# A change to a kernel

A Trainium2 kernel in raw Bass. Each change is traced through the code before it is run; then its result is given, and at the end why.

## The inputs

From the reference program:

~~~python
D_MODEL = 1024
BATCH = 1
SEQ = 256
DEPTH = 1
RET_HEADS = 8
RET_DK = 64
RET_DV = 128
RET_CHUNK = 128
ROPE_BASE = 10000.0
SB_HEADS = 8
SB_DH = 64
SB_BLOCK = 128
PEER_HEADS = 8
N_KEYS = 128
N_EXPERTS = N_KEYS * N_KEYS
PEER_TOPK = 16
PEER_DKEY = 256
PEER_CHUNK = 128
EPS = 1e-6
RET_QK = RET_HEADS * RET_DK
RET_V = RET_HEADS * RET_DV
SB_W = SB_HEADS * SB_DH
IN_SIZES = (RET_QK, RET_QK, RET_V, RET_V, SB_W, SB_W, SB_W, D_MODEL, D_MODEL)
IN_WIDTH = sum(IN_SIZES)
DEPTH_2 = 2
CHUNK = 64
N_MIXERS = 2
N_A_LAYERS = (DEPTH_2 + 1) // 2
N_B_LAYERS = DEPTH_2 // 2
SGU_CHUNK = 2 * CHUNK
SGU_HALF = D_MODEL
SGU_GROUPS = 16
SGU_GROUP_DIM = SGU_HALF // SGU_GROUPS
RWKV_HEAD_DIM = 64
RWKV_HEADS = D_MODEL // RWKV_HEAD_DIM
DECAY_LORA = 64
AAA_LORA = 64
GATE_LORA = 160
GN_EPS = 64e-5
N_SHIFT_MIX = 6
FFN_DIM = 2816
CONV_WIDTH = 3
RMS_EPS = 1e-6
_drawn_inputs = setup_inputs
def setup_inputs(seed=0):
    out = dict(first_inputs(seed))
    for name, value in second_inputs(seed + 1).items():
        if name != "x":
            out[name + "_2"] = value
    return out
def setup_inputs(seed=0):
    import zlib
    import numpy as np
    out = dict(_drawn_inputs(seed))
    spreads = {}
    factors = {'ret_k_norm': 2.995,
     'ret_group_norm': 2.78,
     'sb_q_norm': 3.978,
     'sb_k_norm': 4.257,
     'sgu_b_in_2': 3.666,
     'sgu_g_v_2': 5.213,
     'rwkv_w1_2': 8.0,
     'rwkv_w2_2': 8.0,
     'rwkv_a0_2': 3.331,
     'rwkv_a1_2': 8.0,
     'rwkv_a2_2': 8.0,
     'rwkv_k_k_2': 3.266,
     'rwkv_ln_w_2': 3.01,
     'rwkv_ln_b_2': 7.784,
     'ffn_conv_b_2': 3.216}
    for name, (base, spread) in spreads.items():
        noise = np.random.default_rng([zlib.crc32(name.encode()), seed]).standard_normal(out[name].shape)
        drawn = base * np.exp(spread * noise) if base else spread * noise
        out[name] = __import__('jax').numpy.asarray(drawn.astype(out[name].dtype))
    for name, factor in factors.items():
        out[name] = (out[name] * factor).astype(out[name].dtype)
    return out
~~~

## The kernel

This version passes the check below. Parts that the changes do not touch are left out, as marked.

~~~python
import numpy as np
import concourse.bass as bass
from concourse import mybir
P = 128
D = 1024
KT = D // P
SEQ = 256
TC = SEQ // P
HEADS = 8
DK = 64
DV = 128
N_KEYS = 128
# ... lines 13 to 16 left out
RCH = 64
NRC = SEQ // RCH
PAIRS = 8
# ... lines 20 to 30 left out
RQ, RK, RV, SQ, SK, SV, RG, GA, GB = 0, 512, 1024, 2048, 2560, 3072, 3584, 4608, 5632
PROJ_W = 6656
# ... lines 33 to 44 left out
PARAM_AT = {}
_at = 0
for _n, _w in PARAM_PARTS:
    PARAM_AT[_n] = _at
    _at += _w
PARAM_W = _at
UNIT_W = 2048
RAW_SLOTS = 5
HI_SLOTS = 3
UNIT_PARTS = [("WIN", 26), ("BRET", 4), ("BSB", 2), ("WOUT", 4), ("WQ", 8), ("SV", 4), ("SU", 4), ("WS", 1), ("SOUT", 4),
              ("LORA1", 1), ("K", 4), ("LORA2", 1), ("R", 4), ("GATE1", 1), ("V", 4), ("GATE2", 1), ("WO", 4)]
UNIT_AT = {}
_at = 0
for _n, _w in UNIT_PARTS:
    UNIT_AT[_n] = _at
# ... lines 60 to 64 left out
IN_RING = {}
# ... lines 66 to 68 left out
SLOT_OF = [n % RAW_SLOTS if n < UNIT_AT["LORA1"] else (n - UNIT_AT["LORA1"]) % RAW_SLOTS for n in range(N_UNITS)]
BEFORE = [max([m for m in range(n) if SLOT_OF[m] == SLOT_OF[n]], default=None) for n in range(N_UNITS)]
N_WIN = 13
ROWS_RING = 8
class BankPlan:
    def __init__(self):
        self.uses = [0] * 8
        self.fills = [0] * 8
        self.at = {}
        self.next = 0
        self.held = set()
    def hold(self, names):
        self.held = {self.at[n][0] for n in names}
    def take(self, name, fills=1):
        while self.next in self.held:
            self.next = (self.next + 1) % 8
        b = self.next
        self.next = (b + 1) % 8
# ... lines 87 to 92 left out
        self.eng, self.sem, self.n = eng, sem, 0
# ... lines 94 to 101 left out
def build(nc, d_x, d_const, d_param, d_rows, d_ring, d_k12, d_u, d_v, d_up, d_down, d_brow, d_final, d_out, upto=99):
    plan = BankPlan()
    sems = {}
    def S(name):
        if name not in sems:
            sems[name] = nc.alloc_semaphore(name)
        return sems[name]
# ... lines 109 to 122 left out
    param = keep("param", [PARAM_W])
    K12_AT = at
    k12 = keep("k12", [2, 128])
    X = keep("X", [TC, D])
# ... lines 127 to 129 left out
    XT_AT = at - KT * SEQ
# ... lines 131 to 138 left out
    unit_raw = [view(f"unit_raw{n}", w, [UNIT_W]) for n, w in enumerate(raw_at)]
    unit_lo = [view(f"unit_lo{n}", w, [UNIT_W], F32R) for n, w in enumerate(raw_at)]
    HI_AT = RING_AT + RAW_SLOTS * UNIT_W
    unit_hi = [view(f"unit_hi{n}", HI_AT + UNIT_W * n, [UNIT_W], F32R) for n in range(HI_SLOTS)]
    ARENA_AT = RING_AT + (RAW_SLOTS + HI_SLOTS) * UNIT_W
# ... lines 144 to 158 left out
    proj = view("proj", ARENA_AT, [TC, PROJ_W])
    a = ARENA_AT + TC * PROJ_W
    qkT = view("qkT", a, [4, 4, SEQ])
# ... lines 162 to 164 left out
    Z = view("Z", a, [4, 384])
    a += 2048
    PT = view("PT", EXTRA_AT, [2, 384])
    W = view("W", a, [4, 384])
    a += 1536
    x_hi = view("x_hi", XT_AT, [KT, SEQ], F32R)
    x_lo_attn = view("x_lo_attn", a, [KT, SEQ], F32R)
# ... lines 172 to 174 left out
    sb_hi = view("sb_hi", ARENA_AT + SQ, [4, SEQ], F32R)
# ... lines 176 to 201 left out
    HALF_TILES = N_KEYS // 2
# ... lines 203 to 226 left out
    GROUPS = SEQ // 4
# ... lines 228 to 271 left out
    MIX, SPLIT = [m[0] for m in mixes], list(splits)
# ... lines 273 to 327 left out
    drained = [S(f"bank{b}_drained") for b in range(8)]
    raw_loaded = [S(f"raw{i}_loaded") for i in range(RAW_SLOTS)]
    release = {}
    hi_made = {}
    def wait_loaded(eng, n):
        same = [m for m in range(n + 1) if SLOT_OF[m] == SLOT_OF[n]]
        eng.wait_ge(raw_loaded[SLOT_OF[n]], 16 * sum(2 if m in (UNIT_AT["LORA1"], UNIT_AT["LORA2"]) else 1 for m in same))
    def wait_released(eng, n):
        eng.wait_ge(*release[n])
    def wait_filled(eng, name):
        b, _, fills = plan.at[name]
        eng.wait_ge(filled[b], fills)
        return PS[b]
    def wait_drained(eng, name):
        b, k, _ = plan.at[name]
        eng.wait_ge(drained[b], k + 1)
    def drain(name, ins):
        ins.then_inc(drained[plan.at[name][0]], 1)
# ... lines 346 to 354 left out
    def wait_x(eng, i, c, j):
        if i == 0:
            eng.wait_ge(S(f"x{c}_loaded"), 16)
        elif i % 2:
# ... lines 359 to 364 stand in the diff
        if i in split_by_token:
# ... lines 366 to 372 stand in the diff
        n, w = (4, P) if i in split_by_token else (2, SEQ)
# ... lines 374 to 378 left out
    with nc.Block() as block:
        @block.tensor
        def _(pe):
            mm = nc.tensor.matmul
            def fill(name, fills=1):
                b, k, _ = plan.take(name, fills)
                if k:
                    pe.wait_ge(drained[b], k)
                return PS[b]
            def full(name, ins):
                ins.then_inc(filled[plan.at[name][0]], 1)
            def release_when_filled(n, name):
                b, _, fills = plan.at[name]
                release[n] = (filled[b], fills)
            def parts(n, kt):
                h = SPLIT_UNITS.index(n)
                hi, lo = (w[:, :].rearrange("p (k n) -> p k n", k=kt) for w in (hi_tile(h), unit_lo[SLOT_OF[n]]))
# ... lines 396 to 399 left out
            def transposes_of_tokens(i, c):
                banks = [2 * c, 2 * c + 1] if i in split_by_token else range(4)
                for b in banks:
# ... lines 403 to 408 left out
                    full(("xt", i, b), t)
# ... lines 410 to 412 left out
            halves_done = [0]
# ... lines 414 to 446 stand in the diff
                    hi, lo, wait_hi, wait_lo = parts(n + half, 4)
                    at_ = lambda x, k, c: x[:, 4 * half + k, c * P:(c + 1) * P]
                    wait_hi()
                    if tokens_last and half == halves - 1:
                        for c in range(TC):
                            for k in range(4):
                                mm(outs[c][:, :], at_(x_hi_, k, c), hi[:, k, :], start=half == 0 and k == 0, stop=False)
                                mm(outs[c][:, :], at_(x_lo_, k, c), hi[:, k, :], start=False, stop=False)
                            wait_lo()
                            for k in range(4):
                                t = mm(outs[c][:, :], at_(x_hi_, k, c), lo[:, k, :], start=False, stop=k == 3)
                            full((name, j, c), t)
                            if between and halves == 1 and c == 0:
                                between()
                        release_when_filled(n + half, (name, j, TC - 1))
                        continue
                    for c in range(TC):
                        for k in range(4):
                            if arrived and c == 0:
                                arrived(4 * half + k)
                            mm(outs[c][:, :], at_(x_hi_, k, c), hi[:, k, :], start=half == 0 and k == 0, stop=False)
                            mm(outs[c][:, :], at_(x_lo_, k, c), hi[:, k, :], start=False, stop=False)
                    wait_lo()
                    last_half = half == halves - 1
                    for c in range(TC):
                        for k in range(4):
                            t = mm(outs[c][:, :], at_(x_hi_, k, c), lo[:, k, :], start=False, stop=last_half and k == 3)
                        if last_half:
                            full((name, j, c), t)
                    if last_half:
                        release_when_filled(n + half, (name, j, TC - 1))
                    else:
                        t.then_inc(S("first_half_done"), 1)
                        halves_done[0] += 1
                        release[n + half] = (S("first_half_done"), halves_done[0])
                        if between:
                            between()
            def cols(name, n, b, x_hi_, x_lo_, arrived=None):
                hi, lo, wait_hi, wait_lo = parts(n, KT)
# ... lines 486 to 500 left out
            def first_cols(name, n, x_hi_, x_lo_, i):
                units = [parts(n + b, KT) for b in range(2)]
                outs = [fill((name, b)) for b in range(2)]
# ... lines 504 to 525 left out
            def heads_turned(s):
                for c in range(TC):
                    wait_drained(pe, ("proj", (0, 1, 4, 5)[s], c))
                for g in range(2):
                    o = fill(("qk", s, g))
                    for j in range(4):
                        m, c = 2 * g + j // 2, j % 2
                        at_ = (RQ, RK, SQ, SK)[s] + m * P
# ... lines 534 to 556 left out
            def stick_sums(half):
                pe.wait_ge(S("softplus_ready"), half + 1)
                for h in range(4):
                    o = fill(("cum", 4 * half + h))
                    mm(o[:, 0:256], C("from_on"), SP[:, h, 0:256], start=True, stop=False)
                    mm(o[:, 128:256], C("ones"), SP[:, h, 256:384], start=False, stop=True)
                    full(("cum", 4 * half + h), mm(o[:, 256:384], C("from_on"), SP[:, h, 256:384], start=True, stop=True))
            def stick_values(half):
                wait_drained(pe, ("proj", 6, 1))
                pe.wait_ge(S("stick_w_ready"), half + 1)
                o = fill(("sb", half))
                for h in range(4):
                    r = slice(DK * (h % 2), DK * (h % 2) + DK)
                    at_ = (h // 2) * SEQ
                    v = [proj[:, c, SV + (4 * half + h) * DK:SV + (4 * half + h + 1) * DK] for c in range(TC)]
                    mm(o[r, at_:at_ + SEQ], v[0], W[:, h, 0:SEQ], start=True, stop=False)
                    t = mm(o[r, at_ + P:at_ + SEQ], v[1], W[:, h, SEQ:384], start=False, stop=True)
                full(("sb", half), t)
            def retention_turned(b):
                o = fill(("rt", b))
                for j in range(4):
                    h, c = 2 * b + j // 2, j % 2
                    wait_drained(pe, ("ry", h))
                    t = nc.tensor.transpose(o[:, j * P:(j + 1) * P], Y[:, c, h * DV:(h + 1) * DV], ident)
                full(("rt", b), t)
            def mixed_turned(banks):
                for b in banks:
# ... lines 584 to 588 left out
                    full(("mt", b), t)
            for j in range(N_WIN):
# ... lines 591 to 597 stand in the diff
                    heads_turned(0)
                    heads_turned(1)
# ... lines 600 to 602 left out
                if 8 <= j <= 11:
                    ret_values(2 * j - 16)
                    ret_values(2 * j - 15)
                    plan.hold([("ry", h) for h in range(max(0, 2 * j - 18), 2 * j - 14)])
                if j == N_WIN - 1:
                    plan.hold([])
                if 7 <= j <= 10:
                    ret_scores(2 * j - 14)
                    ret_scores(2 * j - 13)
                if 8 <= j <= 11:
                    plan.hold([("ry", 2 * j - 16), ("ry", 2 * j - 15)])
                if j == 8:
# ... lines 615 to 632 stand in the diff
                wait_drained(pe, ("sb", half))
            rows("yb", UNIT_AT["BSB"], 0, sb_hi, sb_lo, halves=1)
            rows("yb", UNIT_AT["BSB"] + 1, 1, sb_hi, sb_lo, halves=1, tokens_last=True, between=lambda: mixed_turned((0, 1)))
            rows("wo", UNIT_AT["WOUT"], 0, mix_hi, mix_lo, arrived=lambda k: wait_drained(pe, ("mt", k // 2)), between=lambda: mixed_turned((2, 3)))
            rows("wo", UNIT_AT["WOUT"] + 2, 1, mix_hi, mix_lo, tokens_last=True)
            if upto < 3:
                return
            transposes_of_norm(1)
# ... lines 641 to 662 stand in the diff
                for k in range(KT):
# ... lines 664 to 679 left out
            for c in range(TC):
# ... lines 681 to 684 left out
                full(("pk", c), t)
            for i in range(PICK_ROUND, HALF_ROUND):
                hidden_round(i)
            def gate_group(group, q):
                pe.wait_ge(S("onehots_ready"), group + 1)
# ... lines 690 to 695 stand in the diff
            with pe.Fori(HALF_ROUND + 1, N_KEYS // ROWS_RING) as i:
                for q in range(ROWS_RING):
                    gate_group(i * ROWS_RING + (q - HALF_TILES), q)
# ... lines 699 to 759 left out
            def cols_by_parts(name, n, b, x_hi_, x_lo_, hi_arrived, lo_arrived):
                hi, lo, wait_hi, wait_lo = parts(n, KT)
# ... lines 762 to 779 left out
            def feed_forward(l):
# ... lines 781 to 806 left out
                def up(n, s, before):
                    for v in range(2):
                        pe.wait_ge(S(f"up_hi{v}_ready"), n + (base_ + 1))
                        for m in range(2):
# ... lines 811 to 814 left out
                            lo = up_lo[l]
# ... lines 816 to 1073 left out
            def turned(th):
                pe.wait_ge(S("ys_ready"), 2 * th + 2)
                for b in range(2):
                    o = fill(("yt", th, b), 2)
                    ends = [None, None]
                    for j in range(4):
                        for half in range(2):
                            for par in range(2):
                                r = head(par)
                                at_ = j * P + half * RCH
                                ends[par] = mm(o[r, at_:at_ + RCH], ys[r, 2 * th + half, 4 * b + j, :], ident[r, r], start=True, stop=True)
                    full_by_heads(("yt", th, b), ends)
            def out_rows(j, c):
                o = fill(("wo2", j, c))
                for half in range(2):
                    n = UNIT_AT["WO"] + 2 * j + half
                    hi, lo, wait_hi, wait_lo = parts(n, 4)
# ... lines 1091 to 1119 left out
        def _(sp):
            def load(n, free=False):
                if BEFORE[n] is not None and not free:
                    wait_released(sp, BEFORE[n])
                raw, src = unit_raw[SLOT_OF[n]], d_ring[IN_RING[n]]
                if n == UNIT_AT["LORA1"]:
                    for i in range(2):
                        sp.dma_start(lora1[:, 0, :, i, :], src[:, 512 * i:512 * i + 512].rearrange("p (k n) -> p k n", k=KT)).then_inc(raw_loaded[SLOT_OF[n]], 16)
                elif n == UNIT_AT["LORA2"]:
                    for i in range(2):
# ... lines 1130 to 1141 stand in the diff
            last = {1: UNIT_AT["BRET"], 2: UNIT_AT["WQ"]}.get(upto, UNIT_AT["SV"])
            for n in range(3, last):
                load(n)
            if upto >= 3:
# ... lines 1146 to 1148 left out
                for q in range(ROWS_RING):
                    sp.dma_start(rows_raw[q][:, :], d_u[q]).then_inc(S(f"u{q}_loaded"), 16)
                with sp.Fori(1, N_KEYS // ROWS_RING) as i:
                    for q in range(ROWS_RING):
                        sp.wait_ge(S("hidden_filled"), i * ROWS_RING + (q + 1 - ROWS_RING))
                        sp.dma_start(rows_raw[q][:, :], d_u[i * ROWS_RING + q]).then_inc(S(f"u{q}_loaded"), 16)
# ... lines 1155 to 1253 left out
        def _(act):
# ... lines 1255 to 1271 left out
            def hi_of(name, dst, gain=None):
                o = wait_filled(act, name)
                for m in range(2):
                    scale = 1.0 if gain is None else col(gain[0], gain[1] + m)
                    t = A(dst[:, m, :], o[:, m * SEQ:(m + 1) * SEQ], ACT.Copy, scale=scale)
                t.then_inc(S("turned_hi"), 1)
                hi_made[name] = len(hi_made) + 1
            def norm_split(i, gain, banks=range(4)):
                hi = xu_hi if i in (1, 3, 5) else x_hi
                for b in banks:
                    o = wait_filled(act, ("xt", i, b))
                    for k, w, part in turned_parts(i, b, o):
                        t = A(hi[:, k, w], part, ACT.Copy, scale=col(gain, k))
                    t.then_inc(S("x_hi_ready"), 1)
            made = [0]
            def units_ahead(last):
                while made[0] <= last:
                    n = made[0]
                    made[0] += 1
                    if n in WHOLE_UNITS:
                        continue
                    h = SPLIT_UNITS.index(n)
                    if h >= HI_SLOTS and h < len(SPLIT_UNITS) - 1:
                        wait_released(act, SPLIT_UNITS[h - HI_SLOTS])
                    wait_loaded(act, n)
                    A(hi_tile(h)[:, :], unit_raw[SLOT_OF[n]][:, :], ACT.Copy).then_inc(S("unit_hi_ready"), 1)
            def copy(name, dst):
                o = wait_filled(act, name)
# ... lines 1300 to 1308 stand in the diff
                    o = wait_filled(act, ("proj", j, c))
                    drain(("proj", j, c), A(proj[:, c, j * 512:(j + 1) * 512], o[:, :], ACT.Silu if j < 9 else ACT.Sigmoid))
            def rows_squared(p):
                for n in range(2):
                    h = 2 * p + n
                    act.wait_ge(S("ret_centred"), h + 1)
                    o = PS[plan.at[("ry", h)][0]]
                    for c in range(TC):
                        at_ = 400 + 2 * h + c
                        A(ret_junk[:, 2 * n + c, :], o[:, c * DV:(c + 1) * DV], ACT.Square, accum_out=stat[:, at_:at_ + 1]).then_inc(S("ret_squared"), 1)
# ... lines 1319 to 1321 left out
            def retention_hi(b):
# ... lines 1323 to 1328 stand in the diff
                        act.wait_ge(S("qk_ms"), s)
                    for c in range(TC):
                        o = wait_filled(act, ("proj", j, c))
                        A(tmp[:, 0, c * 512:(c + 1) * 512], o[:, :], ACT.Square).then_inc(S("qk_squared"), 1)
# ... lines 1333 to 1367 stand in the diff
            for b in range(4):
                hi_of(("mt", b), mix_hi[:, 2 * b:2 * b + 2, :])
                if b == 1:
                    units_ahead(UNIT_AT["WOUT"] + 2)
            units_ahead(UNIT_AT["WOUT"] + 3)
            if upto < 3:
                return
            units_ahead(UNIT_AT["WQ"] + 1)
            norm_sums(1)
            norm_split(1, "norm_ffn")
            units_ahead(UNIT_AT["WQ"] + 2)
            for b in range(8):
# ... lines 1380 to 1387 stand in the diff
                A(table[:, t, :], PS[q % 4][:, SEQ:], ACT.Gelu_apprx_tanh).then_inc(S("hidden_used"), 1)
            def hidden_lo_part(t, q):
                act.wait_ge(S("hidden_filled"), t + 1)
                A(hidden_lo[:, :], PS[q % 4][:, 0:SEQ], ACT.Copy).then_inc(S("hidden_lo_ready"), 1)
            def hidden_gelu_of_sum(t, q, first=False):
                act.wait_ge(S("hidden_added"), t - (HALF_TILES - 1))
                if not first:
                    act.wait_ge(S("hidden_in_table"), t - HALF_TILES)
                A(hidden_act[:, :], PS[q % 4][:, SEQ:], ACT.Gelu_apprx_tanh).then_inc(S("hidden_used"), 1)
            def hidden_round(i, first=False):
                for q in range(ROWS_RING):
# ... lines 1399 to 1402 left out
                    act.wait_ge(S(f"u{q}_loaded"), i * 16 + 16)
# ... lines 1404 to 1435 left out
            def output_round(i, first=False):
                for q in range(ROWS_RING):
                    t = i * ROWS_RING + q
                    act.wait_ge(S(f"u{q}_loaded"), i * 16 + 16 * (N_KEYS // ROWS_RING + 1))
                    if not (first and q < 2):
                        act.wait_ge(S("rows_used"), t - 1)
                    A(rows_hi[q % 2][:, :], rows_raw[q][:, :], ACT.Copy).then_inc(S("v_hi_ready"), 1)
                    if first and q == 0:
                        act.wait_ge(S("gates_applied"), GROUPS)
                        act.wait_ge(S("hidden_filled"), N_KEYS)
# ... lines 1446 to 1452 stand in the diff
                output_round(i)
            for n in range(2):
                if upto >= 5:
                    units_ahead(UNIT_AT["SV"] + n)
# ... lines 1457 to 1488 left out
            def feed_forward(l):
                base_ = FBLOCKS * l
                at_ = PARAM_AT[f"conv{l}"]
                before = (16 * 6 * l, 16 * 5 * l)
                def hi_up(n, s, turn, half=None):
                    for v in range(2) if half is None else (half,):
                        act.wait_ge(S(f"up{s}{v}_loaded"), turn + (before[s] + 16))
                        A(whole(up_hi[s][v]), whole(up_raw[l][s][v]), ACT.Copy).then_inc(S(f"up_hi{v}_ready"), 1)
                def hi_down(n, s, turn):
                    act.wait_ge(S(f"down{s}_loaded"), turn + (before[s] + 16))
                    A(whole(down_hi[s]), whole(down_raw[s]), ACT.Copy).then_inc(S("down_hi_ready"), 1)
                def block_(n, s, first):
                    if not first:
                        act.wait_ge(S("h_raw_ready"), n + (base_ - 1))
                    for j in range(4):
                        act.wait_ge(S("up_filled"), n * 4 + (4 * base_ + j + 1))
                        A(acc[:, s, j, :], PS[j][:, 0:SEQ], ACT.Copy).then_inc(S("tap2_ready"), 1)
                        act.wait_ge(S("z_added"), n * 4 + (4 * base_ + j + 1))
                        tap = lambda k: param[:, bass.ds(n * 16 + (at_ + 4 * j + k), 1)]
                        A(acc[:, s, j, :], PS[j][:, SEQ:], ACT.Identity, scale=tap(2), bias=tap(3)).then_inc(S("tap2_ready"), 1)
                    act.wait_ge(S("up_used"), n * 4 + (4 * base_ + 2))
                    A(gate[:, s, :, :], acc[:, s, 0:2, :], ACT.Silu).then_inc(S("silu_ready"), 1)
                    act.wait_ge(S("h_raw_ready"), n + (base_ + 1))
                    A(whole(h_hi[s]), whole(h_raw[s]), ACT.Copy).then_inc(S("h_hi_ready"), 1)
                hi_up(0, 0, 0, 0)
                norm_sums(3 + 2 * l, lambda: hi_up(0, 0, 0, 1))
                norm_split(3 + 2 * l, f"norm_ffn{l}")
                hi_up(1, 1, 0)
# ... lines 1517 to 1545 left out
            def mix_hi_of(name):
                _, x, _ = mixes[MIX.index(name)]
# ... lines 1548 to 1661 left out
            def rows_deviation(c):
                act.wait_ge(S("ys_ms"), c + 1)
                at_ = 128 + PAIRS * c
# ... lines 1665 to 1690 left out
        def _(ve):
# ... lines 1692 to 1695 left out
            def norm_rows(i, add=None):
                def add_eps(c):
                    ve.wait_ge(S("norm_ss"), 4 * i + norm_order(i).index((c, 0)) + 1)
                    V.tensor_scalar(norm_ss(i, c, 0), norm_ss(i, c, 0), EPS, None, ALU.add).then_inc(S("norm_ms"), 1)
                def scaled(c):
                    ve.wait_ge(S("norm_sd"), 2 * i + c + 1)
                    step(V.reciprocal(norm_rs(i, c), norm_sd(i, c)))
# ... lines 1703 to 1708 stand in the diff
                            t = V.tensor_scalar(XN[:, c, w], X[:, c, w], norm_rs(i, c), None, ALU.mult)
# ... lines 1710 to 1719 left out
                    scaled(0)
# ... lines 1721 to 1727 stand in the diff
                o = wait_filled(ve, name)
# ... lines 1729 to 1735 left out
                        t = V.scalar_tensor_tensor(dst[:, m, :], src, col(gain[0], gain[1] + m), hi_m, ALU.mult, ALU.subtract)
# ... lines 1737 to 1743 stand in the diff
                        t = V.scalar_tensor_tensor(x_lo_[:, k, w], part, col(gain, k), hi[:, k, w].bitcast(F32), ALU.mult, ALU.subtract)
                    drain(("xt", i, b), t)
            def copy(name, dst):
                o = wait_filled(ve, name)
                drain(name, V.tensor_copy(dst, o[:, :]))
            def add_rows(name):
                def add(c, j):
                    o = wait_filled(ve, (name, j, c))
                    x = X[:, c, j * 512:(j + 1) * 512]
                    drain((name, j, c), V.tensor_tensor(x, o[:, :], x, ALU.add))
                return add
            norm_rows(0)
            ve.wait_ge(S("param_loaded"), 16)
# ... lines 1757 to 1759 left out
            def head_norm(s):
                j, at_ = (0, 1, 4, 5)[s], (RQ, RK, SQ, SK)[s]
# ... lines 1762 to 1775 left out
                        drain(("proj", j, c), V.tensor_tensor(y[c], x[c], gain, ALU.mult))
# ... lines 1777 to 1797 left out
                    drain(("proj", j, c), V.tensor_tensor(y[c][:, :, second], part(c, 1), x[c][:, :, second], ALU.add))
# ... lines 1799 to 1824 left out
            def stick_weights(half):
                for h in range(4):
                    o = wait_filled(ve, ("cum", 4 * half + h))
                    drain(("cum", 4 * half + h), V.tensor_tensor(Z[:, h, :], Z[:, h, :], o[:, 0:384], ALU.subtract))
                wait_drained(ve, ("cum", 4 * half + 3))
                V.tensor_copy(stat[:, 480:481], C("ones")[:, 0:1]).then_inc(S("stick_log_ready"), 1)
            def stick_out(half):
                two = slice(2 * half, 2 * half + 2)
                lo_of(("sb", half), sb_lo[:, two, :], sb_hi[:, two, :])
            def centred(p):
                sums = lambda h: stat[:, 384 + 2 * h:386 + 2 * h]
                rows_of = lambda h: wait_filled(ve, ("ry", h))[:, 0:SEQ].rearrange("p (c e) -> p c e", c=TC)
                for h in (2 * p, 2 * p + 1):
                    step.mark(V.tensor_reduce(sums(h), rows_of(h), AX, ALU.add))
                step.sync()
                for h in (2 * p, 2 * p + 1):
                    y = rows_of(h)
                    V.scalar_tensor_tensor(y, bc(sums(h).unsqueeze(2), [TC, DV]), -1.0 / DV, y, ALU.mult, ALU.add).then_inc(S("ret_centred"), 1)
            def scaled_and_gated(p):
                ve.wait_ge(S("ret_sd"), p + 1)
                step(V.reciprocal(stat[:, 448 + 4 * p:452 + 4 * p], stat[:, 416 + 4 * p:420 + 4 * p]))
                for h in (2 * p, 2 * p + 1):
                    o = wait_filled(ve, ("ry", h))
                    for c in range(TC):
                        wait_drained(ve, ("proj", 7 + h // 4, c))
# ... lines 1850 to 1853 left out
            def retention_lo(b):
                two = slice(2 * b, 2 * b + 2)
                lo_of(("rt", b), ret_lo[:, two, :], ret_hi[:, two, :], ("ret_group_norm", 2 * b))
            for n in range(4):
                decayed(2 * n)
                decayed(2 * n + 1)
                if n == 1:
                    stick_logits(0)
# ... lines 1862 to 1880 stand in the diff
                two = slice(2 * b, 2 * b + 2)
                lo_of(("mt", b), mix_lo[:, two, :], mix_hi[:, two, :])
            gates = lambda at_, c, j: proj[:, c, at_ + j * 512:at_ + (j + 1) * 512]
            half_rows = lambda c, j: Y[:, c, j * 512:(j + 1) * 512]
            for j in range(2):
                for c in range(TC):
                    wait_drained(ve, ("proj", 9 + j, c))
                    o = wait_filled(ve, ("ya", j, c))
                    drain(("ya", j, c), V.tensor_tensor(half_rows(c, j), o[:, :], gates(GA, c, j), ALU.mult))
            for j in range(2):
                for c in range(TC):
                    wait_drained(ve, ("proj", 11 + j, c))
# ... lines 1893 to 2020 left out
                def add(c, h):
                    last = c == TC - 1 and h == 1
                    ve.wait_ge(*((S(ready), count) if last else (S("first_rows_summed"), 3 * turn + 2 * c + h + 1)))
                    x = X[:, c, h * 512:(h + 1) * 512]
                    V.tensor_tensor(x, PS[4 + 2 * c + h][:, :], x, ALU.add).then_inc(S(sem), 1)
# ... lines 2026 to 2049 left out
                drain(("sp", b), V.tensor_tensor(y_lo[:, 2 * b:2 * b + 2, :], PS[plan.at[("sp", b)][0]][:, :],
                                                 y_hi[:, 2 * b:2 * b + 2, :].bitcast(F32), ALU.subtract))
# ... lines 2052 to 2066 left out
            def feed_forward(l):
                base_ = FBLOCKS * l
                at_ = PARAM_AT[f"conv{l}"]
# ... lines 2070 to 2072 left out
                def block_(n, s, first):
# ... lines 2074 to 2084 left out
                    if not first:
                        ve.wait_ge(S("down_done"), n + (base_ - 1))
                    V.tensor_tensor(whole(h_raw[s]), gate[:, s, :, :], acc[:, s, 2:4, :], ALU.mult).then_inc(S("h_raw_ready"), 1)
                    ve.wait_ge(S("h_hi_ready"), n + (base_ + 1))
                    V.tensor_tensor(whole(h_lo[s]), whole(h_raw[s]), as_f32(h_hi[s]), ALU.subtract).then_inc(S("h_lo_ready"), 1)
                norm_rows(3 + 2 * l, add_rows("wo2" if l else "so"))
                norm_split(3 + 2 * l, f"norm_ffn{l}", xf_lo)
                lo_up(0, 0)
                lo_up(1, 1)
                block_(0, 0, True)
# ... lines 2095 to 2097 left out
                with ve.Fori(1, FBLOCKS // 2 - 1) as i:
# ... lines 2099 to 2120 left out
            def mixed(name):
                _, x, mu = mixes[MIX.index(name)]
# ... lines 2123 to 2125 left out
            def mix_lo_of(name):
                hi, lo = splits[name]
                _, x, _ = mixes[MIX.index(name)]
# ... lines 2129 to 2302 left out
        def _(g):
# ... lines 2304 to 2331 left out
            def hidden_into_table(m, groups):
                g.wait_ge(S("hidden_used"), m + (HALF_TILES + 1))
                g.wait_ge(S("gates_applied"), groups)
                h = table[:, m + HALF_TILES, :]
                nc.gpsimd.tensor_tensor(h, hidden_act[:, :], h, ALU.mult).then_inc(S("hidden_in_table"), 1)
# ... lines 2337 to 2339 left out
            for q in range(ROWS_RING):
                u_lo(HALF_ROUND, q)
                if q >= 2:
                    hidden_into_table(q - 2, q)
            with g.Fori(HALF_ROUND + 1, N_KEYS // ROWS_RING) as i:
                for q in range(ROWS_RING):
# ... lines 2346 to 2359 stand in the diff
                activations_lo(N_KEYS // ROWS_RING - 1, q)
                n = UNIT_AT["SV"] + q // 4
                if q % 4 == 0:
                    g.wait_ge(S("unit_hi_ready"), SPLIT_UNITS.index(n) + 1)
# ... lines 2364 to 2477 left out
def _layout(inputs):
# ... lines 2479 to 2513 left out
    rows = np.stack([f[n][0] for n in ("ret_q_norm", "ret_k_norm", "sb_q_norm", "sb_k_norm")])
# ... lines 2515 to 2530 left out
def _program(nc, arrays, upto=99):
# ... lines 2532 to 2542 left out
~~~

## The check

Each version is built for the chip and then run in the instruction-level simulator with its race detector on. The run must end, and the outputs must be finite and agree with the reference within bounds. A version can fail by a data race, a semaphore race, a deadlock, NaN or inf, wrong values, a read of memory that it has not written, or a refusal by the build. The simulator fills memory that was never written with NaN and refuses most reads of bytes that still belong to an earlier tile.

## Change 1, to the kernel above

~~~diff
--- before.py
+++ after.py
@@ -359,6 +359,7 @@
             wait_drained(eng, ({1: "wo", 3: "so", 5: "wo2"}[i], j, c))
         else:
             eng.wait_ge(S("experts_added" if i == 2 else "ffn_added"), {2: 0, 4: 0, 6: 4}[i] + 2 * c + j + 1)
+    turn_order = {0: (0, 2, 1, 3)}
     split_by_token = (0, 2)
     split_before = {0: 0, 1: 4, 2: 8, 3: 12, 5: 16}
     def places(i, b):
@@ -366,7 +367,7 @@
             return [(4 * (b % 2) + n, b // 2) for n in range(4)]
         return [(2 * b + n // 2, n % 2) for n in range(4)]
     def wait_x_hi(eng, i, b):
-        eng.wait_ge(S("x_hi_ready"), split_before[i] + b + 1)
+        eng.wait_ge(S("x_hi_ready"), split_before[i] + turn_order.get(i, range(4)).index(b) + 1)
     def wait_x_lo(eng, i, b):
         wait_drained(eng, ("xt", i, b))
     def turned_parts(i, b, o):
@@ -414,33 +415,40 @@
             def rows_first(name, n, x_hi_, x_lo_, i, groups):
                 outs = [fill((name, 0, c)) for c in range(TC)]
                 at_ = lambda x, k, c: x[:, k, c * P:(c + 1) * P]
+                lows = []
                 for g, group in enumerate(groups):
                     units = [parts(n + half, 4) for half in group]
                     for c in range(TC):
                         if c and g == 0 and i:
                             transposes_of_tokens(i, c)
                         for half, (hi, _, wait_hi, _) in zip(group, units):
-                            wait_hi()
+                            if i or half:
+                                wait_hi()
                             for k in range(4):
+                                if i == 0 and half == 0 and k == 0:
+                                    pe.wait_ge(S("first_half_hi_ready"), 1)
+                                if i == 0 and half == 0 and k == 2:
+                                    wait_hi()
                                 wait_x_hi(pe, i, 2 * c + half)
                                 mm(outs[c][:, :], at_(x_hi_, 4 * half + k, c), hi[:, k, :], start=half == 0 and k == 0, stop=False)
                         for half, (hi, _, _, _) in zip(group, units):
                             for k in range(4):
                                 wait_x_lo(pe, i, 2 * c + half)
                                 mm(outs[c][:, :], at_(x_lo_, 4 * half + k, c), hi[:, k, :], start=False, stop=False)
-                    for half, (_, lo, _, wait_lo) in zip(group, units):
-                        wait_lo()
-                        for c in range(TC):
-                            for k in range(4):
-                                t = mm(outs[c][:, :], at_(x_hi_, 4 * half + k, c), lo[:, k, :], start=False, stop=half == 1 and k == 3)
-                            if half:
-                                full((name, 0, c), t)
+                    lows += zip(group, units)
+                for half, (_, lo, _, wait_lo) in lows:
+                    wait_lo()
+                    for c in range(TC):
+                        for k in range(4):
+                            t = mm(outs[c][:, :], at_(x_hi_, 4 * half + k, c), lo[:, k, :], start=False, stop=half == 1 and k == 3)
                         if half:
-                            release_when_filled(n + half, (name, 0, TC - 1))
-                        else:
-                            t.then_inc(S("first_half_done"), 1)
-                            halves_done[0] += 1
-                            release[n + half] = (S("first_half_done"), halves_done[0])
+                            full((name, 0, c), t)
+                    if half:
+                        release_when_filled(n + half, (name, 0, TC - 1))
+                    else:
+                        t.then_inc(S("first_half_done"), 1)
+                        halves_done[0] += 1
+                        release[n + half] = (S("first_half_done"), halves_done[0])
             def rows(name, n, j, x_hi_, x_lo_, halves=2, arrived=None, tokens_last=False, between=None):
                 outs = [fill((name, j, c)) for c in range(TC)]
                 for half in range(halves):
@@ -591,7 +599,8 @@
                 if j == 0:
                     rows_first("proj", UNIT_AT["WIN"], x_hi, x_lo_attn, 0, ([0], [1]))
                 else:
-                    rows("proj", UNIT_AT["WIN"] + 2 * j, j, x_hi, x_lo_attn)
+                    amid = {10: lambda: stick_sums(0), 11: lambda: stick_values(0), 12: lambda: stick_sums(1)}
+                    rows("proj", UNIT_AT["WIN"] + 2 * j, j, x_hi, x_lo_attn, between=amid.get(j) if upto >= 2 else None)
                 if upto < 2:
                     continue
                 if j == 6:
@@ -615,18 +624,14 @@
                     stick_scores(0)
                 if j == 9:
                     pe.wait_ge(S("const_loaded"), 16)
-                    stick_sums(0)
                 if j == 10:
-                    stick_values(0)
                     stick_scores(1)
-                if j == 11:
-                    stick_sums(1)
                 if j >= 10:
                     retention_turned(j - 10)
             if upto < 2:
                 return
+            retention_turned(3)
             stick_values(1)
-            retention_turned(3)
             for j in range(2):
                 rows("ya", UNIT_AT["BRET"] + 2 * j, j, ret_hi, ret_lo, arrived=None if j else lambda k: wait_drained(pe, ("rt", k // 2)))
             for half in range(2):
@@ -641,22 +646,22 @@
             first_cols("pq", UNIT_AT["WQ"], xu_hi, x_lo, 1)
             for b in range(2, 8):
                 cols("pq", UNIT_AT["WQ"] + b, b, xu_hi, x_lo)
-            for b in range(8):
-                wait_drained(pe, ("pq", b))
             pe.wait_ge(S("k12_loaded"), 16)
-            for c in range(TC):
-                for g in range(4):
+            plan.next = 0
+            for g in range(4):
+                for b in (2 * g, 2 * g + 1):
+                    wait_drained(pe, ("pq", b))
+                for c in range(TC):
                     o = fill(("ps", c, g))
                     for j in range(4):
                         m = 4 * g + j
                         t = mm(o[:, j * P:(j + 1) * P], qT[:, m, c * P:(c + 1) * P], k12[:, m % 2, :], start=True, stop=True)
                     full(("ps", c, g), t)
-            for b in range(8):
-                used = plan.uses[b]
-                pe.wait_ge(drained[b], used)
             def hidden(t, q, first, wide=False):
                 o = PS[q % 4]
-                if not (first and q < 4):
+                if first and q < 4:
+                    pe.wait_ge(drained[q], plan.uses[q])
+                else:
                     pe.wait_ge(S("hidden_used"), t - 3)
                 pe.wait_ge(S("u_hi_ready"), t + 1)
                 hi, lo = (w.rearrange("p (k e) -> p k e", k=KT) for w in (rows_hi[q % 2][:, :], rows_lo[q][:, :]))
@@ -690,6 +695,8 @@
                 for j in range(4):
                     t = mm(PS[6 + q % 2][:, j * N_KEYS:(j + 1) * N_KEYS], onehot2[:, j, :], onehot1[:, j, :], start=True, stop=True)
                 t.then_inc(S("gates_filled"), 1)
+            for b in (6, 7):
+                pe.wait_ge(drained[b], plan.uses[b])
             for q in range(ROWS_RING):
                 gate_group(q, q)
                 hidden(HALF_TILES + q, q, False, wide=True)
@@ -1130,12 +1137,16 @@
                         sp.dma_start(raw[DK * i:DK * i + DK, 0:D], src[0:DK, D * i:D * i + D]).then_inc(raw_loaded[SLOT_OF[n]], 16)
                 else:
                     sp.dma_start(raw[:, :], src).then_inc(raw_loaded[SLOT_OF[n]], 16)
-            for c in range(TC):
-                sp.dma_start(X[:, c, :], d_x[c * P:(c + 1) * P, :]).then_inc(S(f"x{c}_loaded"), 16)
+            first_cols_ = PARAM_AT["conv0"]
+            sp.dma_start(X[:, 0, :], d_x[0:P, :]).then_inc(S("x0_loaded"), 16)
             sp.dma_start(const[:, 0:P], d_const[:, 0:P]).then_inc(S("ident_loaded"), 16)
-            sp.dma_start(param[:, :], d_param).then_inc(S("param_loaded"), 16)
-            for n in range(3):
+            sp.dma_start(param[:, 0:first_cols_], d_param[:, 0:first_cols_]).then_inc(S("param_loaded"), 16)
+            sp.dma_start(X[:, 1, :], d_x[P:2 * P, :]).then_inc(S("x1_loaded"), 16)
+            sp.dma_start(unit_raw[0][:, 0:1024], d_ring[IN_RING[0]][:, 0:1024]).then_inc(S("first_half_loaded"), 16)
+            sp.dma_start(unit_raw[0][:, 1024:], d_ring[IN_RING[0]][:, 1024:]).then_inc(raw_loaded[0], 16)
+            for n in range(1, 3):
                 load(n)
+            sp.dma_start(param[:, first_cols_:], d_param[:, first_cols_:]).then_inc(S("param_loaded"), 16)
             sp.dma_start(qk_gain[:, :, :], d_rows).then_inc(S("gain_loaded"), 16)
             sp.dma_start(const[:, P:], d_const[:, P:]).then_inc(S("const_loaded"), 16)
             sp.dma_start(k12[:, :, :], d_k12).then_inc(S("k12_loaded"), 16)
@@ -1300,9 +1311,15 @@
                 drain(name, A(dst, o[:, :], ACT.Copy))
             norm_sums(0)
             act.wait_ge(S("param_loaded"), 16)
-            norm_split(0, "norm_attn", (0, 1))
-            units_ahead(0)
-            norm_split(0, "norm_attn", (2, 3))
+            norm_split(0, "norm_attn", (0,))
+            act.wait_ge(S("first_half_loaded"), 16)
+            A(unit_hi[0][:, 0:1024], unit_raw[0][:, 0:1024], ACT.Copy).then_inc(S("first_half_hi_ready"), 1)
+            wait_loaded(act, 0)
+            A(unit_hi[0][:, 1024:], unit_raw[0][:, 1024:], ACT.Copy).then_inc(S("unit_hi_ready"), 1)
+            made[0] = 1
+            norm_split(0, "norm_attn", (2, 1))
+            units_ahead(1)
+            norm_split(0, "norm_attn", (3,))
             units_ahead(2)
             def gated(j):
                 for c in range(TC):
@@ -1323,6 +1340,11 @@
                 hi_of(("rt", b), ret_hi[:, 2 * b:2 * b + 2, :], ("ret_group_norm", 2 * b))
             for j in range(N_WIN):
                 units_ahead(2 * j + 3)
+                if upto >= 2 and j == 10:
+                    act.wait_ge(S("stick_log_ready"), 1)
+                    A(W[:, :, :], Z[:, :, :], ACT.Exp).then_inc(S("stick_w_ready"), 1)
+                if upto >= 2 and j == 11:
+                    hi_of(("sb", 0), sb_hi[:, 0:2, :])
                 if upto >= 2 and j in (0, 1, 4, 5):
                     s = (0, 1, 4, 5).index(j)
                     if s:
@@ -1333,35 +1355,38 @@
                 elif j < 7:
                     for c in range(TC):
                         copy(("proj", j, c), proj[:, c, j * 512:(j + 1) * 512])
+                if 7 <= j < N_WIN - 1 or upto < 2 and j >= 7:
+                    gated(j)
+                if upto >= 2 and j == 7:
+                    for s in (2, 3):
+                        for g in range(2):
+                            copy(("qk", s, g), qkT[:, s, 2 * g:2 * g + 2, :])
+                if upto >= 2 and j == N_WIN - 1:
+                    act.wait_ge(S("stick_log_ready"), 2)
+                    A(W[:, :, :], Z[:, :, :], ACT.Exp).then_inc(S("stick_w_ready"), 1)
+                    retention_hi(2)
+                    retention_hi(3)
                 if upto >= 2 or 2 * j + 4 < UNIT_AT["BRET"]:
                     units_ahead(2 * j + 4)
                 if upto >= 2 and j in (0, 1, 4, 5):
                     act.wait_ge(S("qk_ms"), s + 1)
                     A(stat[:, 128 + 16 * s:144 + 16 * s], stat[:, 64 + 16 * s:80 + 16 * s], ACT.Sqrt, scale=1.0 / DK, bias=eps).then_inc(S("qk_sd"), 1)
-                if 7 <= j < N_WIN - 1 or upto < 2 and j >= 7:
-                    gated(j)
                 if upto < 2:
                     continue
-                if j in (6, 7):
-                    for s in (2 * j - 12, 2 * j - 11):
+                if j == 6:
+                    for s in (0, 1):
                         for g in range(2):
                             copy(("qk", s, g), qkT[:, s, 2 * g:2 * g + 2, :])
-                if j == 10:
-                    hi_of(("sb", 0), sb_hi[:, 0:2, :])
                 if j in (8, 10):
                     act.wait_ge(S("minus_abs_ready"), (j - 6) // 2)
                     step(A(SP[:, :, :], SP[:, :, :], ACT.Exp))
                     A(SP[:, :, :], SP[:, :, :], ACT.Ln, bias=C("ones")[:, 0:1]).then_inc(S("ln_ready"), 1)
-                if j in (9, 11):
-                    act.wait_ge(S("stick_log_ready"), (j - 7) // 2)
-                    A(W[:, :, :], Z[:, :, :], ACT.Exp).then_inc(S("stick_w_ready"), 1)
                 if 8 <= j <= 11:
                     rows_squared(j - 8)
-                if j >= 10:
+                if j in (10, 11):
                     retention_hi(j - 10)
             if upto < 2:
                 return
-            retention_hi(3)
             hi_of(("sb", 1), sb_hi[:, 2:4, :])
             gated(N_WIN - 1)
             units_ahead(UNIT_AT["WOUT"] + 1)
@@ -1380,8 +1405,8 @@
                 units_ahead(min(UNIT_AT["WQ"] + 3 + b, UNIT_AT["SV"] - 1))
                 if b % 2:
                     copy(("pq", b), qT[:, 2 * b:2 * b + 2, :])
-            for c in range(TC):
-                for g in range(4):
+            for g in range(4):
+                for c in range(TC):
                     copy(("ps", c, g), sc[:, c, 4 * g:4 * g + 4, :])
             def hidden_gelu(t, q):
                 act.wait_ge(S("hidden_filled"), t + 1)
@@ -1446,7 +1471,7 @@
                     A(a_hi[q % 2][:, :], table[:, t, :], ACT.Copy).then_inc(S("a_hi_ready"), 1)
                     if first and q == 0:
                         hidden_gelu_of_sum(N_KEYS - 1, ROWS_RING - 1)
-                    if first and q == 1:
+                    if first and q == 2:
                         act.wait_ge(S("hidden_in_table"), N_KEYS - HALF_TILES)
             output_round(0, True)
             with act.Fori(1, N_KEYS // ROWS_RING - 2) as i:
@@ -1703,6 +1728,8 @@
                     for j in range(2):
                         w = slice(j * 512, (j + 1) * 512)
                         wait_x(ve, i, c, j)
+                        if (i, c, j) == (6, 0, 1):
+                            add(1, 1)
                         if i == 6:
                             t = V.scalar_tensor_tensor(XN[:, c, w], X[:, c, w], norm_rs(i, c), g_final[:, w], ALU.mult, ALU.mult)
                         else:
@@ -1721,7 +1748,7 @@
                 else:
                     scaled(0)
                     add_eps(1)
-                if add:
+                if add and i < 6:
                     add(*order[3])
                 scaled(1)
             def lo_of(name, dst, hi, gain=None):
@@ -1737,7 +1764,7 @@
                 drain(name, t)
             def norm_split(i, gain, x_lo_):
                 hi = xu_hi if i in (1, 3, 5) else x_hi
-                for b in range(4):
+                for b in turn_order.get(i, range(4)):
                     o = wait_filled(ve, ("xt", i, b))
                     wait_x_hi(ve, i, b)
                     for k, w, part in turned_parts(i, b, o):
@@ -1862,19 +1889,20 @@
                     centred(0)
                 if n == 2:
                     scaled_and_gated(0)
+                    centred(1)
                     stick_weights(0)
-                    centred(1)
                 if n == 3:
                     scaled_and_gated(1)
-                    stick_out(0)
                     stick_logits(1)
                     centred(2)
+            stick_out(0)
             scaled_and_gated(2)
             retention_lo(0)
-            stick_weights(1)
             centred(3)
             scaled_and_gated(3)
-            for b in (1, 2, 3):
+            retention_lo(1)
+            stick_weights(1)
+            for b in (2, 3):
                 retention_lo(b)
             stick_out(1)
             def mixed_lo(b):
@@ -2346,14 +2374,17 @@
                     u_lo(i, q)
                     m = i * ROWS_RING + (q - 2 - HALF_TILES)
                     hidden_into_table(m, m + 2)
-            for m in (N_KEYS - HALF_TILES - 2, N_KEYS - HALF_TILES - 1):
-                hidden_into_table(m, GROUPS)
+            hidden_into_table(N_KEYS - HALF_TILES - 2, GROUPS)
             if upto < 4:
                 return
             def activations_lo(i, q):
                 g.wait_ge(S("a_hi_ready"), i * ROWS_RING + (q + 1))
                 nc.gpsimd.tensor_tensor(a_lo[q % 2][:, :], table[:, i * ROWS_RING + q, :], a_hi_f[q % 2], ALU.subtract).then_inc(S("a_lo_ready"), 1)
-            with g.Fori(0, N_KEYS // ROWS_RING - 1) as i:
+            activations_lo(0, 0)
+            hidden_into_table(N_KEYS - HALF_TILES - 1, GROUPS)
+            for q in range(1, ROWS_RING):
+                activations_lo(0, q)
+            with g.Fori(1, N_KEYS // ROWS_RING - 1) as i:
                 for q in range(ROWS_RING):
                     activations_lo(i, q)
             for q in range(ROWS_RING):
~~~

### Trace

1. Diff in order.
- `turn_order` makes block 0's transposes drain as 0,2,1,3; it touches the `x_hi_ready` indices.
- `rows_first` splits unit 0's hi wait (`first_half_hi_ready`) and collects its lo products in `lows`.
- `rows` gets `between`: `stick_sums(0)` inside j=10, `stick_values(0)` inside j=11, `stick_sums(1)` inside j=12. The old calls go, and `retention_turned(3)` moves before `stick_values(1)`.
- `ps` runs g-major with `plan.next = 0`; drained waits become per bank (0-3 in `hidden`, 6 and 7 before the gates).
- SP splits param into two DMAs on `param_loaded`, and splits unit 0.
- ACT: first splits, W exponentials, `hi_of` of sb 0, the `qk` copies, `gated` and `retention_hi` move; one `hidden_in_table` wait goes from q=1 to q=2.
- Vector: final add moved; stick and retention order changed.
- GpSimd: the last `hidden_into_table` comes after `activations_lo(0, 0)`.

2. `turn_order`. ACT increments `x_hi_ready` for b = 0,2,1,3. `wait_x_hi` gives b=0→1, b=2→2, b=1→3, b=3→4. PE asks 2*c+half: c=0 half 0 needs 1, c=1 half 0 needs block 2, value 2. Vector loops in the same order. Indices agree.

3. Unit 0 hi. ACT writes `unit_hi[0][:, 0:1024]` (k=0,1 of 512 columns), then 1024: after `wait_loaded(act, 0)`. PE waits `first_half_hi_ready` at k=0 and `wait_hi()` at k=2. `made[0] = 1` keeps unit 0 from being made twice. For half 1 PE needs unit 1, made by `units_ahead(1)` after blocks 2 and 1. For i=0, c=0, half 0, PE needs only x_hi block 0. The lo part of unit 0 uses the first half too; ACT waited for both loads before `unit_hi_ready`, so a lo made after that increment sees both.

4. Does `lows` release properly? Group [0] then [1] for i=0; all hi products precede the lo ones. Half 0 releases unit 0 by `first_half_done`, half 1 by the full bank. SP's load of unit 5 waits for unit 0's release, and ACT's unit 3 hi waits for it too. Neither is needed by j=0. No cycle.

5. Param. Both DMAs do `.then_inc(S("param_loaded"), 16)`, and waits ask 16. A total of 32 exists only now, so no old wait can ask it, and the diff adds none. The Trainium skill's DMA page says two DMAs in flight sharing one semaphore can meet a wait with mixed increments, and that completion is not FIFO per issuing engine. Nothing between the two DMAs waits for the first. So 16 may be reached by mixed parts, and `tap` reads the conv columns with no printed wait for the second DMA. This is a possible C, with a later B. Whether it trips depends on overlapping completions.

6. Banks around j=10. Call j=8's proj banks 0,1. The number of fills in `stick_scores` is not printed; with four, ry2,ry3 are in 6,7 and held. proj 10 takes 2,3 and cum 0-3 takes 4,5,0,1. Six unheld banks, six takes, so no open output is overwritten. Then ry4 takes bank 2 and waits for proj 10's drain. ACT gives it in `gated(10)`, after `wait_ge(S("stick_log_ready"), 1)`. Vector reaches `stick_weights(0)` after decayed 4,5, `scaled_and_gated(0)` and `centred(1)`, all fed by j=9 and earlier. It proceeds.

7. Is Z overwritten by `stick_logits(1)` before ACT reads it into W, since `stick_values(0)` no longer precedes `stick_scores(1)`? PE's fill of ry4 waits for `gated(10)`, which ACT issues after the exp, and ACT is strict FIFO. `stick_scores(1)` follows that fill, and Vector needs its result. The order holds through that drain.

8. j=11. proj 11 fills; `stick_values(0)` fills sb 0; ACT's `units_ahead(23 + 2)` waits for unit 22, released before `between()`. ACT does `hi_of(("sb", 0), ...)`, then `gated(11)`. Then PE takes ry6, ry7 and runs `plan.hold([("ry", 2 * j - 16), ("ry", 2 * j - 15)])`, holding those two. `retention_turned(1)` takes the next unheld bank. In the numbering of step 6: ry6=0, ry7=1, rt1=2.

9. j=12. `rows` runs while ry6, ry7 are still held, because `plan.hold([])` comes after it. proj 12 takes 3 and 4. `between` runs after the first half: cum 4-7 takes 5, 6, 7, then skips 0,1 and takes 2 (rt1, drained by `retention_lo(1)` ahead of `stick_weights(1)`). `next` is now 3. The relative result does not depend on the unseen count: rt1, two proj and four cum are seven takes over six unheld banks, so the next is proj 12's c=0 bank.

10. After `rows`, `plan.hold([])`, then `retention_turned(2)` begins with `fill(("rt", 2))`. `take` gives bank 3, and `pe.wait_ge(drained[b], k)` counts proj 12, c=0. Who drains it? `7 <= j < N_WIN - 1` excludes j=12; only `gated(N_WIN - 1)` after the loop does.

11. What stands before that on ACT? In j=12: wait `stick_log_ready` 2, the exp, `retention_hi(2)`, `retention_hi(3)`; after the loop `hi_of(("sb", 1), ...)`, then `gated(N_WIN - 1)`. `retention_hi(2)` does `wait_filled` on rt 2. PE fills rt 2 only after bank 3 is drained; ACT drains bank 3 only after rt 2 is filled. That is a cycle.

12. Could the old order have had it too? There cum 4-7 were taken in j=11: held 0,1, cum 2,3,4,5, rt1 6, proj 12 in 7 and 2, then rt2 3, sb1 4, rt3 5. proj 12's banks were not reused before `gated`. So the move of `stick_sums(1)` into j=12 creates the cycle.

13. Remaining places. `ps`: PE waits pq 2g and 2g+1 before group g, and each fill waits for its bank. Banks 0-3 are awaited in `hidden`, 6 and 7 before gates; the lines for 4 and 5 are left out. GpSimd: `activations_lo(0, 0)` waits `a_hi_ready` 1, given before ACT's last gelu, and then the last table product runs; ACT waits for it at q=2, after `a_hi_ready` 2. With `first and q == 2` placed after the copy, ACT needs `rows_used` 1 first, which rows 0 and its lo supply. The order `activations_lo(0,0)`, table, q=1 gives no cycle. Final norm: `add(1, 1)` precedes XN of (0,1) and `scaled(1)`.

14. Weighing. The PE/ACT cycle on proj 12's first bank holds on every schedule. The shared `param_loaded` count is met earlier in time but only as a possible overlap. The forecast is a deadlock in the last input-projection trip, with the semaphore race second.

Verdict before the run: it deadlocks (chance of passing: 7 in 100).

### Result

The version deadlocked.

~~~text
DeadlockException: Deadlock detected!
simulate(): machine quiescent with 17 timeline(s) still parked — deadlock:
  core 0 I-11826: parked on SemWait { wait: SyncWait { sync_type: semaphore, id: 101, ant_name: Some("bank1_filled"), wait_mode: sem_ge_imm, wait_value: Some(9), wait_reg: None }, receive_overhead_ns: 11 }
  core 0 I-1288: parked on SemWait { wait: SyncWait { sync_type: semaphore, id: 109, ant_name: Some("bank1_drained"), wait_mode: sem_ge_imm, wait_value: Some(8), wait_reg: None }, receive_overhead_ns: 12 }
  core 0 I-14535: parked on SemWait { wait: SyncWait { sync_type: semaphore, id: 125, ant_name: Some("unit_hi_ready"), wait_mode: sem_ge_imm, wait_value: Some(29), wait_reg: None }, receive_overhead_ns: 35 }
  core 0 I-8624: parked on SemWait { wait: SyncWait { sync_type: semaphore, id: 127, ant_name: Some("first_half_done"), wait_mode: sem_ge_imm, wait_value: Some(14), wait_reg: None }, receive_overhead_ns: 0 }
[cut]
~~~

## Trying a fix

Steps 10 and 11 found this: PE parks on `bank1_drained` 8 and ACT likely on `bank1_filled` 9, both for `("rt", 2)`; the printed message is cut. The repair supplies `gated(12)` before `retention_hi(2)`. Step 5's `param_loaded` race also gets its own semaphore.

~~~diff
--- before.py
+++ after.py
@@ -1147,5 +1147,5 @@
             for n in range(1, 3):
                 load(n)
-            sp.dma_start(param[:, first_cols_:], d_param[:, first_cols_:]).then_inc(S("param_loaded"), 16)
+            sp.dma_start(param[:, first_cols_:], d_param[:, first_cols_:]).then_inc(S("param_rest_loaded"), 16)
             sp.dma_start(qk_gain[:, :, :], d_rows).then_inc(S("gain_loaded"), 16)
             sp.dma_start(const[:, P:], d_const[:, P:]).then_inc(S("const_loaded"), 16)
@@ -1359,4 +1359,5 @@
                     gated(j)
                 if upto >= 2 and j == 7:
+                    act.wait_ge(S("param_rest_loaded"), 16)
                     for s in (2, 3):
                         for g in range(2):
@@ -1365,4 +1366,5 @@
                     act.wait_ge(S("stick_log_ready"), 2)
                     A(W[:, :, :], Z[:, :, :], ACT.Exp).then_inc(S("stick_w_ready"), 1)
+                    gated(j)
                     retention_hi(2)
                     retention_hi(3)
@@ -1389,5 +1391,4 @@
                 return
             hi_of(("sb", 1), sb_hi[:, 2:4, :])
-            gated(N_WIN - 1)
             units_ahead(UNIT_AT["WOUT"] + 1)
             for b in range(4):
@@ -1882,4 +1883,5 @@
                 two = slice(2 * b, 2 * b + 2)
                 lo_of(("rt", b), ret_lo[:, two, :], ret_hi[:, two, :], ("ret_group_norm", 2 * b))
+            ve.wait_ge(S("param_rest_loaded"), 16)
             for n in range(4):
                 decayed(2 * n)
~~~

`gated(12)` needs only proj 12, which PE fills after `stick_sums(1)`, so it drains both banks before rt 2 and rt 3 take them; sb 1 then takes a cum bank that `stick_weights(1)` drained. The second param DMA waits for nothing, so its new waits add no cycle. Risks are one more semaphore, a left-out reader of late param columns on another engine, and the left-out waits for banks 4 and 5. Chance of passing: 77 in 100.

The patched version passed the check.

The run confirms that the cycle is gone; it was not run on a chip. The cure is real: `gated(12)` now drains both proj 12 banks before their refill. It gives up keeping that gating behind `retention_hi(2)`, `retention_hi(3)` and the sb 1 copy. The `param_rest_loaded` edits were not tested alone, and their waits stand earlier than the printed `tap` reads need, a choice made around left-out lines.

## Why change 1 failed

The deciding rule comes from the code: `fill` waits for every earlier drain of its bank, so no drain may stand, on its engine, behind a wait for that same fill. Before the change the takes of `stick_sums(1)` fell in j=11, which kept the proj 12 banks out of every fill that ACT awaits before `gated`. The Trainium skill's PSUM page gives ScalarE a strict FIFO, so a chip would hang too (not run).

The trace in hindsight. The forecast of a deadlock was right. Steps 9 to 11 decided it, and step 12's bank sequence for the old order also holds.

Step 13 says ACT waits "at q=2, after `a_hi_ready` 2". The wait follows the copy of q=2, so three increments precede it.

Step 6's bank labels rest on a guess of four fills in the unprinted `stick_scores`, but its result does not. With ry2 and ry3 held, proj 10 and cum 0-3 are six takes over six free banks, so ry4 takes the bank of `("proj", 10, 0)` whatever the labels. Step 7's ordering for Z then holds without the guess.

Step 5 found a sound second fault but left it to "overlapping completions". With DMA increments of 16 on one semaphore and a first wait for 16, as here, an uncounted increment is safe only when ordered after the wait or after the increments that the wait counted. The second `param_loaded` DMA is ordered after neither, so the wait for 16 races by order, whatever the timing. Step 14's "only as a possible overlap" repeats the slip. The printed part of the failing run's message does not report this race, and the patched version no longer shares that semaphore.

To carry over. When fills or drains change their order, recount the planner's takes up to the next fill of each bank, with the banks held at that point. Then check that the reused bank's drain does not stand, directly or through other engines, behind a wait for that same fill. Here `stick_sums(1)` crossed no hold or release: it moved only past the takes of rt 1 and proj 12.
